# Reordering of ScalarE and VectorE work in the last layer's output projection and seven-product MLP rounds

A Trainium2 kernel in raw Bass, reviewed for correctness before it was run.

## The reference

~~~python
import jax, jax.numpy as jnp
from jax import lax
import numpy as np
D_MODEL = 1024
BATCH = 1
SEQ = 1024
DEPTH = 2
DEC_BATCH = 8
DEC_SEQ = 1
PAST_LEN = 2048
PAGE_SIZE = 128
N_MIXERS = 2
HEAD_DIM = 64
RWKV_HEADS = D_MODEL // HEAD_DIM
DECAY_LORA = 64
AAA_LORA = 64
GATE_LORA = 128
N_MIX_VEC = 6
ATT_HEADS = D_MODEL // HEAD_DIM
KV_HEADS = 4
GROUP = ATT_HEADS // KV_HEADS
WINDOW = 128
ATT_BLOCK = 128
ROPE_DIM = HEAD_DIM // 4
ROPE_THETA = 500000.0
D_FF = 4 * D_MODEL
N_RWKV = (DEPTH + N_MIXERS - 1) // N_MIXERS
N_ATTN = DEPTH // N_MIXERS
NORM_EPS = 1e-6
LNX_EPS = 64e-5
N_ADA = 6
kernel_name = 'rwkv7_swa_sink_hybrid_decode_step'
def rms_norm(x, g):
    xf = x.astype(jnp.float32)
    y = xf * lax.rsqrt(jnp.mean(xf * xf, axis=-1, keepdims=True) + NORM_EPS)
    return (y * g.astype(jnp.float32)).astype(x.dtype)
def ada_params(c, w, b):
    m = jax.nn.silu(c) @ w + b
    m = m.reshape(c.shape[0], N_ADA, 1, D_MODEL)
    return [m[:, i] for i in range(N_ADA)]
def pre_norm(x, g, shift, scale):
    return rms_norm(x, g) * (1 + scale) + shift
def rope_partial(x, pos):
    half = ROPE_DIM // 2
    inv_freq = ROPE_THETA ** (-jnp.arange(half, dtype=jnp.float32) / half)
    ang = pos.astype(jnp.float32)[:, None] * inv_freq[None, :]
    cos = jnp.cos(ang)[:, None, :]
    sin = jnp.sin(ang)[:, None, :]
    xf = x[..., :ROPE_DIM].astype(jnp.float32)
    x1, x2 = xf[..., :half], xf[..., half:]
    rot = jnp.concatenate([x1 * cos - x2 * sin, x2 * cos + x1 * sin], axis=-1).astype(x.dtype)
    return jnp.concatenate([rot, x[..., ROPE_DIM:]], axis=-1)
def sink_softmax(scores, sink):
    s = sink[:, :, None, None]
    m = jnp.maximum(jnp.max(scores, axis=-1, keepdims=True), s)
    p = jnp.exp(scores - m)
    return p / (jnp.sum(p, axis=-1, keepdims=True) + jnp.exp(s - m))
def sq_relu_mlp(h, w_up, w_down):
    return jnp.square(jax.nn.relu(h @ w_up)) @ w_down
def wkv7_step(state, inp):
    r_t, w_t, k_t, v_t, a_t, b_t = inp
    sa = jnp.einsum('bhij,bhj->bhi', state, a_t)
    state = (state * w_t[:, :, None, :] + sa[..., None] * b_t[:, :, None, :]
             + v_t[..., None] * k_t[:, :, None, :])
    y = jnp.einsum('bhij,bhj->bhi', state, r_t)
    return state, y
def rwkv7_time_mix(h, shift_prev, wkv_prev, mix, w_r, w_k, w_v, w_o, w0, w1, w2,
                   a0, a1, a2, g1, g2, k_k, k_a, r_k, lnx_g, lnx_b):
    B, S, D = h.shape
    H, N = RWKV_HEADS, HEAD_DIM
    f32 = jnp.float32
    prev = jnp.concatenate([shift_prev[:, None, :].astype(h.dtype), h[:, :-1]], axis=1)
    xx = prev - h
    xr, xw, xk, xv, xa, xg = [h + xx * mix[i] for i in range(N_MIX_VEC)]
    r = xr @ w_r
    k = xk @ w_k
    v = xv @ w_v
    w = -jax.nn.softplus(-(w0 + jnp.tanh(xw @ w1) @ w2)) - 0.5
    a = jax.nn.sigmoid(a0 + (xa @ a1) @ a2)
    g = jax.nn.sigmoid(xg @ g1) @ g2
    heads = lambda t: t.reshape(B, S, H, N).astype(f32)
    kk = heads(k * k_k)
    kk = kk / jnp.maximum(jnp.sqrt(jnp.sum(kk * kk, axis=-1, keepdims=True)), 1e-12)
    k = k * (1 + (a - 1) * k_a)
    r_h, k_h, v_h, a_h = heads(r), heads(k), heads(v), heads(a)
    decay = jnp.exp(-jnp.exp(heads(w)))
    seq_first = lambda t: jnp.moveaxis(t, 1, 0)
    xs = tuple(seq_first(t) for t in (r_h, decay, k_h, v_h, -kk, kk * a_h))
    state, y = lax.scan(wkv7_step, wkv_prev.astype(f32), xs)
    y = jnp.moveaxis(y, 0, 1)
    mu = jnp.mean(y, axis=-1, keepdims=True)
    var = jnp.mean(jnp.square(y - mu), axis=-1, keepdims=True)
    y = ((y - mu) * lax.rsqrt(var + LNX_EPS) * lnx_g.astype(f32).reshape(H, N)
         + lnx_b.astype(f32).reshape(H, N))
    bonus = jnp.sum(r_h * k_h * r_k.astype(f32), axis=-1, keepdims=True) * v_h
    out = ((y + bonus).reshape(B, S, D).astype(h.dtype) * g) @ w_o
    return out, h[:, -1], state.astype(wkv_prev.dtype)
def qkv_proj(h, w_qkv, b_qkv, pos):
    B, S, _ = h.shape
    qkv = h @ w_qkv + b_qkv
    nq, nk = ATT_HEADS * HEAD_DIM, KV_HEADS * HEAD_DIM
    q = qkv[..., :nq].reshape(B, S, ATT_HEADS, HEAD_DIM)
    k = qkv[..., nq:nq + nk].reshape(B, S, KV_HEADS, HEAD_DIM)
    v = qkv[..., nq + nk:].reshape(B, S, KV_HEADS, HEAD_DIM)
    return rope_partial(q, pos), rope_partial(k, pos), v
def swa_prompt(h, w_qkv, b_qkv, w_o, sink):
    B, S, _ = h.shape
    pos = jnp.arange(S, dtype=jnp.int32)
    q, k, v = qkv_proj(h, w_qkv, b_qkv, pos)
    nb = S // ATT_BLOCK
    qb = q.reshape(B, nb, ATT_BLOCK, KV_HEADS, GROUP, HEAD_DIM)
    kb = k.reshape(B, nb, ATT_BLOCK, KV_HEADS, HEAD_DIM)
    vb = v.reshape(B, nb, ATT_BLOCK, KV_HEADS, HEAD_DIM)
    def with_prev(t):
        prev = jnp.concatenate([jnp.zeros_like(t[:, :1]), t[:, :-1]], axis=1)
        return jnp.concatenate([prev, t], axis=2)
    kw, vw = with_prev(kb), with_prev(vb)
    scores = jnp.einsum('bnqkgd,bnskd->bnkgqs', qb, kw,
                        preferred_element_type=jnp.float32) * (HEAD_DIM ** -0.5)
    blk = jnp.arange(nb, dtype=jnp.int32)[:, None, None]
    qpos = blk * ATT_BLOCK + jnp.arange(ATT_BLOCK, dtype=jnp.int32)[None, :, None]
    kpos = (blk - 1) * ATT_BLOCK + jnp.arange(2 * ATT_BLOCK, dtype=jnp.int32)[None, None, :]
    mask = (kpos <= qpos) & (kpos >= qpos - WINDOW) & (kpos >= 0)
    scores = jnp.where(mask[None, :, None, None], scores, -jnp.inf)
    probs = sink_softmax(scores, sink.astype(jnp.float32).reshape(KV_HEADS, GROUP)).astype(h.dtype)
    o = jnp.einsum('bnkgqs,bnskd->bnqkgd', probs, vw).reshape(B, S, ATT_HEADS * HEAD_DIM)
    w_keep = min(WINDOW, S)
    return o @ w_o, k[:, S - w_keep:], v[:, S - w_keep:]
def swa_sample(h, k_buf, v_buf, w_qkv, b_qkv, w_o, sink):
    B, S, _ = h.shape
    W = k_buf.shape[1]
    qpos = PAST_LEN + jnp.arange(S, dtype=jnp.int32)
    q, k, v = qkv_proj(h, w_qkv, b_qkv, qpos)
    k_all = jnp.concatenate([k_buf.astype(k.dtype), k], axis=1)
    v_all = jnp.concatenate([v_buf.astype(v.dtype), v], axis=1)
    kpos = jnp.concatenate([PAST_LEN - W + jnp.arange(W, dtype=jnp.int32), qpos])
    mask = (kpos[None, :] <= qpos[:, None]) & (kpos[None, :] >= qpos[:, None] - WINDOW)
    qg = q.reshape(B, S, KV_HEADS, GROUP, HEAD_DIM)
    scores = jnp.einsum('bqkgd,bskd->bkgqs', qg, k_all,
                        preferred_element_type=jnp.float32) * (HEAD_DIM ** -0.5)
    scores = jnp.where(mask, scores, -jnp.inf)
    probs = sink_softmax(scores, sink.astype(jnp.float32).reshape(KV_HEADS, GROUP)).astype(h.dtype)
    o = jnp.einsum('bkgqs,bskd->bqkgd', probs, v_all).reshape(B, S, ATT_HEADS * HEAD_DIM)
    return o @ w_o, k_all[:, S:], v_all[:, S:]
def setup_inputs(seed: int = 0) -> dict:
    key = jax.random.key(seed)
    ks = iter(jax.random.split(key, 64))
    f32 = jnp.float32
    def nrm(shape, scale):
        return jax.random.normal(next(ks), shape, f32) * scale
    def uni(shape, lo, hi):
        return jax.random.uniform(next(ks), shape, f32, lo, hi)
    D, H, N = D_MODEL, RWKV_HEADS, HEAD_DIM
    w_buf = min(WINDOW, PAST_LEN)
    qkv_out = (ATT_HEADS + 2 * KV_HEADS) * HEAD_DIM
    return {
        'x_prompt': nrm((BATCH, SEQ, D), 1.0),
        'x_sample': nrm((DEC_BATCH, DEC_SEQ, D), 1.0),
        'c_prompt': nrm((BATCH, D), 1.0),
        'c_sample': nrm((DEC_BATCH, D), 1.0),
        'state_wkv': nrm((N_RWKV, DEC_BATCH, H, N, N), 0.3),
        'state_shift': nrm((N_RWKV, DEC_BATCH, D), 1.0),
        'cache_k': nrm((N_ATTN, DEC_BATCH, w_buf, KV_HEADS, HEAD_DIM), 1.0),
        'cache_v': nrm((N_ATTN, DEC_BATCH, w_buf, KV_HEADS, HEAD_DIM), 1.0),
        'norm1_g': 1.0 + nrm((DEPTH, D), 0.05),
        'norm2_g': 1.0 + nrm((DEPTH, D), 0.05),
        'ada_w': nrm((DEPTH, D, N_ADA * D), 0.5 * D ** -0.5),
        'ada_b': nrm((DEPTH, N_ADA * D), 0.02),
        'mlp_up': nrm((DEPTH, D, D_FF), D ** -0.5),
        'mlp_down': nrm((DEPTH, D_FF, D), D_FF ** -0.5),
        'final_g': 1.0 + nrm((D,), 0.05),
        'rw_mix': uni((N_RWKV, N_MIX_VEC, D), 0.0, 1.0),
        'rw_wr': nrm((N_RWKV, D, D), D ** -0.5),
        'rw_wk': nrm((N_RWKV, D, D), D ** -0.5),
        'rw_wv': nrm((N_RWKV, D, D), D ** -0.5),
        'rw_wo': nrm((N_RWKV, D, D), D ** -0.5),
        'rw_w0': uni((N_RWKV, D), -6.0, 1.0),
        'rw_w1': nrm((N_RWKV, D, DECAY_LORA), D ** -0.5),
        'rw_w2': nrm((N_RWKV, DECAY_LORA, D), 0.5 * DECAY_LORA ** -0.5),
        'rw_a0': nrm((N_RWKV, D), 0.5),
        'rw_a1': nrm((N_RWKV, D, AAA_LORA), D ** -0.5),
        'rw_a2': nrm((N_RWKV, AAA_LORA, D), 0.5 * AAA_LORA ** -0.5),
        'rw_g1': nrm((N_RWKV, D, GATE_LORA), D ** -0.5),
        'rw_g2': nrm((N_RWKV, GATE_LORA, D), GATE_LORA ** -0.5),
        'rw_kk': 0.85 + nrm((N_RWKV, D), 0.05),
        'rw_ka': 1.0 + nrm((N_RWKV, D), 0.05),
        'rw_rk': nrm((N_RWKV, H, N), 0.1),
        'rw_lnx_g': 1.0 + nrm((N_RWKV, D), 0.05),
        'rw_lnx_b': nrm((N_RWKV, D), 0.02),
        'at_wqkv': nrm((N_ATTN, D, qkv_out), D ** -0.5),
        'at_bqkv': nrm((N_ATTN, qkv_out), 0.02),
        'at_wo': nrm((N_ATTN, ATT_HEADS * HEAD_DIM, D), (ATT_HEADS * HEAD_DIM) ** -0.5),
        'at_sink': nrm((N_ATTN, ATT_HEADS), 1.0),
    }
def reference(x_prompt, x_sample, c_prompt, c_sample, state_wkv, state_shift, cache_k, cache_v,
              norm1_g, norm2_g, ada_w, ada_b, mlp_up, mlp_down, final_g,
              rw_mix, rw_wr, rw_wk, rw_wv, rw_wo, rw_w0, rw_w1, rw_w2, rw_a0, rw_a1, rw_a2,
              rw_g1, rw_g2, rw_kk, rw_ka, rw_rk, rw_lnx_g, rw_lnx_b,
              at_wqkv, at_bqkv, at_wo, at_sink):
    xp, xs = x_prompt, x_sample
    bp = xp.shape[0]
    wkv_p, wkv_s, sh_p, sh_s = [], [], [], []
    k_p, k_s, v_p, v_s = [], [], [], []
    for i in range(DEPTH):
        mp = ada_params(c_prompt, ada_w[i], ada_b[i])
        ms = ada_params(c_sample, ada_w[i], ada_b[i])
        hp = pre_norm(xp, norm1_g[i], mp[0], mp[1])
        hs = pre_norm(xs, norm1_g[i], ms[0], ms[1])
        j = i // N_MIXERS
        if i % N_MIXERS == 0:
            prm = (rw_mix[j], rw_wr[j], rw_wk[j], rw_wv[j], rw_wo[j], rw_w0[j], rw_w1[j], rw_w2[j],
                   rw_a0[j], rw_a1[j], rw_a2[j], rw_g1[j], rw_g2[j], rw_kk[j], rw_ka[j], rw_rk[j],
                   rw_lnx_g[j], rw_lnx_b[j])
            zero_shift = jnp.zeros((bp, D_MODEL), hp.dtype)
            zero_wkv = jnp.zeros((bp, RWKV_HEADS, HEAD_DIM, HEAD_DIM), hp.dtype)
            op, shift_new_p, wkv_new_p = rwkv7_time_mix(hp, zero_shift, zero_wkv, *prm)
            os_, shift_new_s, wkv_new_s = rwkv7_time_mix(hs, state_shift[j], state_wkv[j], *prm)
            sh_p.append(shift_new_p)
            wkv_p.append(wkv_new_p)
            sh_s.append(shift_new_s)
            wkv_s.append(wkv_new_s)
        else:
            op, kn_p, vn_p = swa_prompt(hp, at_wqkv[j], at_bqkv[j], at_wo[j], at_sink[j])
            os_, kn_s, vn_s = swa_sample(hs, cache_k[j], cache_v[j], at_wqkv[j], at_bqkv[j],
                                        at_wo[j], at_sink[j])
            k_p.append(kn_p)
            v_p.append(vn_p)
            k_s.append(kn_s)
            v_s.append(vn_s)
        xp = xp + mp[2] * op
        xs = xs + ms[2] * os_
        hp = pre_norm(xp, norm2_g[i], mp[3], mp[4])
        hs = pre_norm(xs, norm2_g[i], ms[3], ms[4])
        xp = xp + mp[5] * sq_relu_mlp(hp, mlp_up[i], mlp_down[i])
        xs = xs + ms[5] * sq_relu_mlp(hs, mlp_up[i], mlp_down[i])
    y_prompt = rms_norm(xp, final_g)
    y_sample = rms_norm(xs, final_g)
    return (y_prompt, y_sample, jnp.stack(wkv_p), jnp.stack(wkv_s), jnp.stack(sh_p), jnp.stack(sh_s),
            jnp.stack(k_p), jnp.stack(k_s), jnp.stack(v_p), jnp.stack(v_s))
_drawn_inputs = setup_inputs
def setup_inputs(seed=0):
    import zlib
    import numpy as np
    out = dict(_drawn_inputs(seed))
    spreads = {}
    factors = {'rw_lnx_g': 7.078, 'rw_lnx_b': 24.479, 'at_bqkv': 3.17, 'at_sink': 8.0}
    for name, (base, spread) in spreads.items():
        noise = np.random.default_rng([zlib.crc32(name.encode()), seed]).standard_normal(out[name].shape)
        drawn = base * np.exp(spread * noise) if base else spread * noise
        out[name] = __import__('jax').numpy.asarray(drawn.astype(out[name].dtype))
    for name, factor in factors.items():
        out[name] = (out[name] * factor).astype(out[name].dtype)
    return out
~~~

## The kernel before

This version passed the check below.

Parts that the change does not touch are left out, as marked.

~~~python
from contextlib import ExitStack, contextmanager
import numpy as np
import concourse.bass as bass
from concourse import mybir
F32 = mybir.dt.float32
F32R = mybir.dt.float32r
ALU = mybir.AluOpType
ACT = mybir.ActivationFunctionType
AX = mybir.AxisListType.X
D = 1024
DB = D // 128
SEQ = 1024
DEC = 8
NV = 1 + DEC
TOK = SEQ + DEC
NT = 3
TT = TOK // NT
HD = 64
HEADS = D // HD
C = 64
NCH = SEQ // C
Y_LAG = 3
Y_PAD = Y_LAG + 1
N_ADA = 6
FF_GROUPS = 4
KV = 4
WIN = 128
EPS = 1e-6
LNX_EPS = 64e-5
DECAY_SCALE = float(np.exp(-0.5))
SCALE = HD ** -0.5
PARAM_TABLES = [
# ... lines 33 to 36 left out
PARAM_AT = {}
# ... lines 38 to 42 left out
CONST_COLS = [("ident", 128), ("ones", 128), ("headsum", 128), ("lt", 64), ("le", 64), ("one64", 64), ("swap", 128)]
# ... lines 44 to 47 left out
CONST_N = _at
# ... lines 49 to 86 left out
class Net:
    def semaphore(self, name):
        self.sems.append(self.nc.alloc_semaphore(name=name))
# ... lines 90 to 101 left out
def build(nc, io):
    with ExitStack() as root:
        net = Net()
        net.nc, net.io, net.done = nc, io, []
        def sb(name, shape, dt=F32):
            return root.enter_context(nc.sbuf_tensor(name, shape, dt))
# ... lines 108 to 113 left out
        def scratch(name, shape):
            return nc.dram_tensor(name, shape, F32).ap()
# ... lines 116 to 125 left out
        with ExitStack() as high:
            panels = 2 * DB * 128
            high.enter_context(nc.sbuf_tensor("below", [128, nc.sbuf_bytes_remaining // 4 - 2 * panels - 6 * TT], F32))
            net.shared = high.enter_context(nc.sbuf_tensor("shared", [128, 6 * TT], F32))
            net.raw = high.enter_context(nc.sbuf_tensor("raw", [128, 2, DB, 128], F32))
            with ExitStack() as first:
                net.raw2 = first.enter_context(nc.sbuf_tensor("raw2", [128, 2, DB, 128], F32))
            net.wL = high.enter_context(nc.sbuf_tensor("wL", [128, 2, DB, 128], F32R))
        net.early = lambda q: [net.shared[:, (3 * q + i) * TT:(3 * q + i + 1) * TT] for i in range(3)]
        with ExitStack() as rwkv:
            def keep(name, shape, dt=F32):
                return rwkv.enter_context(nc.sbuf_tensor(name, shape, dt))
            net.sprev, net.pend, net.step_cols = keep("sprev", [128, DB, DEC]), keep("pend", [128, DB, NCH]), keep("step_cols", [128, DB, 5 * DEC])
            with ExitStack() as mixed:
                net.omix = mixed.enter_context(nc.sbuf_tensor("omix", [128, 48], F32))
                net.sprevH, net.sprevL = (mixed.enter_context(nc.sbuf_tensor(f"sprev{n}", [128, DB, DEC], F32R)) for n in "HL")
                with ExitStack() as under:
                    net.xrow = under.enter_context(nc.sbuf_tensor("x_rows", [128, DB, D], F32))
                    net.first_ring = under.enter_context(nc.sbuf_tensor("ada0_ring", [128, 4, Ada.GROUP], F32))
                net.XH, net.XL = (mixed.enter_context(nc.sbuf_tensor(f"hx{n}", [128, DB, 1 + TOK], F32R)) for n in "HL")
                net.HH, net.HL = net.XH[:, :, 1:1 + TOK], net.XL[:, :, 1:1 + TOK]
                with ExitStack() as lora:
                    with ExitStack() as first:
                        net.kraw = first.enter_context(nc.sbuf_tensor("kvr_raw", [128, 2, DB, 128], F32))
                        net.kwH, net.kwL = (first.enter_context(nc.sbuf_tensor(f"kvr_w{n}", [128, 2, DB, 128], F32R)) for n in "HL")
                    net.lwH, net.lwL = (lora.enter_context(nc.sbuf_tensor(f"lora_w{n}", [128, 2, DB, LORA], F32R)) for n in "HL")
                    with ExitStack() as first:
                        net.s_lateS = nc.alloc_semaphore(name="late_shift")
                        net.X = first.enter_context(nc.sbuf_tensor("X0", [128, DB, TOK], F32))
                        net.hx = first.enter_context(nc.sbuf_tensor("hx", [128, DB, 1 + TOK], F32))
                        with stage(net):
                            stage_front(net)
                    net.s_lateG = nc.alloc_semaphore(name="late_G")
                    with stage(net):
                        stage_loras(net)
                mixed.enter_context(nc.sbuf_tensor("kvr_weights", [128, 6 * DB * 128], F32))
                net.kvr_left = nc.sbuf_bytes_remaining
                with ExitStack() as first:
                    net.BK0 = first.enter_context(nc.sbuf_tensor("first_BK", [128, DB, 2, 2 * C], F32))
                    net.W0 = first.enter_context(nc.sbuf_tensor("first_W", [128, 2, DB, HD], F32))
                net.s_late, net.s_lateX = (nc.alloc_semaphore(name=n) for n in ("late", "late_X"))
                with stage(net):
                    stage_kvr(net)
            net.s_lateY = nc.alloc_semaphore(name="late_Y")
# ... lines 170 to 173 left out
        with ExitStack() as plain:
            one = [plain.enter_context(nc.sbuf_tensor(f"one{n}", [128, DB, TOK], F32R)) for n in "HL"]
            with ExitStack() as pair:
                two = [pair.enter_context(nc.sbuf_tensor(f"two{n}", [128, DB, TOK], F32R)) for n in "HL"]
# ... lines 178 to 190 left out
class Ada:
    GROUP = 2048
    def __init__(self, net, ctx, tag, slots=4, strips=1, strip=None, ring=None, acc=None, accT=None):
        nc = net.nc
        self.net, self.slots = net, slots
        sem = lambda name: net.semaphore(f"{tag}_{name}")
        self.ring = ctx.enter_context(nc.sbuf_tensor(f"{tag}_ring", [128, slots, self.GROUP], F32)) if ring is None else ring
        self.strips = [ctx.enter_context(nc.sbuf_tensor(f"{tag}_strip{i}", [128, 512], F32))[:] for i in range(strips)] if strip is None else [strip]
        self.acc = ctx.enter_context(nc.psum_tensor(f"{tag}_acc", [128, 512], F32)) if acc is None else acc
        self.accT = ctx.enter_context(nc.psum_tensor(f"{tag}_accT", [128, 4, 128], F32)) if accT is None else accT
# ... lines 201 to 259 left out
def stage_tail(net, layer):
# ... lines 261 to 269 left out
    LAST = (FF_GROUPS - 1) * DB
# ... lines 271 to 282 left out
    SPREAD = {1: (0,), 2: (1, 2), 3: (3,), 4: (4,), 5: (5,), 6: (6,), 7: (7,)}
    SQUEEZE = {(0, 1): (0, 1), (1, 0): (2, 3, 4, 5), (1, 1): (6, 7)}
    third = [slice(t * TT, (t + 1) * TT) for t in range(NT)]
    PROMPT = TT - DEC
# ... lines 287 to 289 left out
    ROWS = 3 * DB if layer == 0 else 0
    row_after = {2 + 18 * (i // DB) + 2 * (i % DB): i for i in range(ROWS)}
    strip_after, turn_after, turned_after, bias_after = ({at + 18 * g: g for g in range(ROWS // DB)} for at in (16, 17, 18, 19))
    with ExitStack() as ctx:
        def sb(name, shape, dt=F32):
            return ctx.enter_context(nc.sbuf_tensor(f"t{layer}_{name}", shape, dt))
        def sem(name):
            return net.semaphore(f"t{layer}_{name}")
        def bank(name):
            return ctx.enter_context(nc.psum_tensor(f"t{layer}_{name}", [128, 512], F32))
# ... lines 300 to 308 left out
        EARLY, HERE, OWN = (DB + 2, 0, 2) if layer == 0 else (0, 2, 2)
# ... lines 310 to 321 left out
        else:
# ... lines 323 to 326 left out
            TILES = [(i * 128, 128) for i in range(SEQ // 128)] + [(SEQ, DEC)]
        ident, ones = c_(net, "ident"), c_(net, "ones")
        PLACES = [[X[:, 3 * s + i, third[t]] for i in range(3)] for t, s in ((2, 0), (2, 1))] + [[gsq[:, i, :] for i in range(3)]]
# ... lines 330 to 545 left out
        def _(act):
# ... lines 547 to 615 left out
            def tile(i):
# ... lines 617 to 620 left out
                for h in range(2):
                    act.wait_ge(s_ft, 2 * i + h + 1)
                    if i or h:
                        act.wait_ge(s_fsq, 2 * i + h)
                    act.activation(fsq[0:n], spare[2 * s + h][0:n], ACT.Square, accum_out=ss[0:n, s, h:h + 1]).then_inc(s_fsq, 1)
# ... lines 626 to 897 left out
TQ = TOK // 4
PROLOGUE = 4
PAIRS = FF_GROUPS * DB // 2
FIRST, REST = ("P1", "P2"), ("P6", "P7", "P5", "P4", "P3")
PRODUCTS = FIRST + REST
QUADS = ("11", "22", "21", "12")
# ... lines 904 to 909 left out
def stage_last(net):
# ... lines 911 to 915 left out
    X, raw, wH, wL, shared = net.X, net.raw, net.wH, net.wL, net.shared
    rounds = mlp_rounds()
    R = len(rounds)
    jobs = [("o", m, q) for q in range(4) for m in range(DB)]
    weights, ends, mids, mid_bank = [], {}, [], {}
    def add_down(r, pair, ps, wide):
# ... lines 922 to 925 left out
        for n, (m, s) in enumerate(units):
            mid_bank[len(jobs)] = n
            ends["d", r, m // 2] = len(jobs)
            jobs.append(("d", r, m, pair, s))
    for r, (pair, ps, mid) in enumerate(rounds):
        for name in FIRST:
            weights.append(("p", r, name))
# ... lines 933 to 946 left out
    mids.append((len(jobs), len(jobs) + NT * DB))
    add_down(R, rounds[-1][0], (0, 1), True)
    weight_at = {what: w for w, what in enumerate(weights)}
    job_at = {what: u for u, what in enumerate(jobs)}
# ... lines 951 to 957 left out
    turn, before, piece_at = {}, {}, {}
    for r, (_, ps, _) in enumerate(rounds):
        for p in ps:
            before[r, p] = max((s for s in range(r) if p in rounds[s][1]), default=None)
            turn[r, p] = len(turn)
        for quad in QUADS[:2]:
# ... lines 964 to 968 left out
    PIECES = len(piece_at)
    quarter = [slice(q * TQ, (q + 1) * TQ) for q in range(4)]
    PROMPT = TQ - DEC
    ORDER = (0, 4, 1, 5, 2, 6, 3, 7)
    SPREAD = {1: (0,), 2: (1, 2), 3: (3,), 4: (4,), 5: (5,), 6: (6,), 7: (7,)}
    SUMS = {(2, 3): (0, 2), (2, 4): (2, 4), (2, 5): (4, 7), (2, 6): (7, 10), (2, 7): (10, 12), (3, 0): (12, 16)}
    LATER = 8 + 16 + 28
    fills = []
    for r in range(PROLOGUE):
        fills += [(r, "d", n, 1) for n in range(1, 2 * DB, 2) if r] + [(r, x, 0, n) for x, n in (("P6", 2 if r else 0), ("P7", 2), ("P5", 2), ("P3", 3))]
    step_at, s = {}, 0
    for i, (r, x, n, k) in enumerate(fills):
# ... lines 981 to 983 left out
    with ExitStack() as ctx:
        def sb(name, shape, dt=F32):
            return ctx.enter_context(nc.sbuf_tensor(f"t1_{name}", shape, dt))
        def sem(name):
            return net.semaphore(f"t1_{name}")
        def bank(name):
            return ctx.enter_context(nc.psum_tensor(f"t1_{name}", [128, 512], F32))
        with ExitStack() as under:
            area32 = [under.enter_context(nc.sbuf_tensor(f"t1_plain{i}", [128, n * TQ], F32)) for i, n in enumerate((56, 56, 20))]
# ... lines 993 to 997 left out
        TILES = [(i * 128, 128) for i in range(SEQ // 128)] + [(SEQ, DEC)]
# ... lines 999 to 1018 left out
        G = [area[2][:, 8 * low * TQ:(8 + 8 * low) * TQ].rearrange("p (k t) -> p k t", k=2) for low in range(2)]
# ... lines 1020 to 1031 left out
        UNIT = {"P1": 0, "P2": 1, "P6": 4, "P7": 0, "P5": 2, "P4": 3, "P3": 1}
# ... lines 1033 to 1048 left out
        def _(sp):
# ... lines 1050 to 1055 left out
            def load_up(r, half, second):
                n = 2 * half + second
                if r:
                    sp.wait_ge(s_low, weight_at["p", r - 1, ("P7", "P3", "P5", "P4")[n]] + 1)
                col = (2 * rounds[r][0] + half) * 128
                w = up[second * 512:second * 512 + 512, col:col + 128].rearrange("(k p) m -> p k m", p=128)
                sp.dma_start(raw_unit(n).rearrange("p (k m) -> p k m", k=4), w).then_inc(s_unit[n], 16)
            def load_down(r, i):
                pair = rounds[r - 1][0]
                if i == 0:
                    sp.wait_ge(s_low, weight_at["p", r - 1, "P6"] + 1)
# ... lines 1067 to 1106 left out
        def _(pool):
# ... lines 1108 to 1117 left out
            q11, q12, q21, q22, extra = (raw_unit(n) for n in range(5))
            for r, (_, _, mid) in enumerate(rounds):
                low(weight_at["p", r, "P1"])
                pool.wait_ge(s_unit[2], 16 * (r + 1))
# ... lines 1122 to 1142 left out
        def _(pe):
# ... lines 1144 to 1167 left out
            def product(u):
# ... lines 1169 to 1184 left out
                elif name == "P5":
                    out = acc[2 + p]
                    bank_free(r, 2 + p)
                elif name == "P4":
                    out = acc[p]
                    pe.wait_ge(s_u3, n + 1)
# ... lines 1191 to 1200 left out
            def hidden(u):
                _, r, m, _, (a, z) = jobs[u]
                w, n = weight_at["d", r, m // 2], mid_bank[u]
                s, ps = r - 1, rounds[r - 1][1]
                pe.wait_ge(s_low, w + 1)
                blocks = range(a // TQ, (z - 1) // TQ + 1)
# ... lines 1207 to 1249 left out
        def _(act):
            def out_high(m):
                if m >= 4:
                    act.wait_ge(s_oraw[m % 2], 16 * ((m - 4) // 2 + 1))
                act.activation(wo_place(m)[0], raw[:, m % 2], ACT.Copy).then_inc(s_ohigh, 1)
            def refill(u):
                for w in refill_at.get(u, ()):
                    what = weights[w]
                    act.wait_ge(s_done, u + 1)
                    if what[0] == "d":
                        act.wait_ge(s_unit[4 + what[2] % 2], 16 * (2 * (what[1] - 1) + what[2] // 2 + 1))
                    elif what[2] in ("P1", "P2", "P4"):
                        act.wait_ge(s_unit[UNIT[what[2]]], 16 * (what[1] + 1))
                    else:
                        act.wait_ge(s_wsum, 4 * what[1] + ("P7", "P5", "P6", "P3").index(what[2]) + 1)
                    act.activation(slot(w)[0], raw_unit(unit_of(what)), ACT.Copy).then_inc(s_high, 1)
            def prepare(q, b):
# ... lines 1267 to 1271 left out
                if m == 0:
                    if q >= 2:
                        act.wait_ge(s_one, q - 1)
                    act.activation(sums[q % 2], X[:, m, quarter[q]], ACT.Square).then_inc(s_first, 1)
                else:
                    if q * (DB - 1) + m > 1:
                        act.wait_ge(s_sum, q * (DB - 1) + m - 1)
                    act.activation(sq, X[:, m, quarter[q]], ACT.Square).then_inc(s_sq, 1)
            def roots(q):
                act.wait_ge(s_mean, q + 1)
                act.activation(rs[q % 2], rs[q % 2], ACT.Sqrt).then_inc(s_root, 1)
            def normed(q, k):
                b, n = ORDER[k], TQ if q < 3 else PROMPT
                x = plain_place(q, b)[:, 0:n]
                act.wait_ge(s_xn, q * DB + k + 1)
                act.activation(x, x, ACT.Identity, bias=shift[:, b, 0:1], scale=gain[:, b, 0:1]).then_inc(s_aff, 1)
            def combined_high(n):
                p, c, i = n // 28, n % 28 // 4, n % 4
                if c < 2:
                    act.wait_ge(s_aff, (2 * p + 1) * DB)
                elif c == 6:
                    act.wait_ge(s_aff, (2 * p + 2) * DB)
                    if p:
                        act.wait_ge(s_xs2, DB)
                else:
                    act.wait_ge(s_t, 16 * p + 4 * i + (3, 2, 1, 4)[c - 2])
                if p or c == 6:
                    act.wait_ge(s_done, 4 * DB)
                act.activation(combined(p, c, i, 0), combined(p, c, i, 1, area32), ACT.Copy).then_inc(s_ch, 1)
            def fill(r, x, n=0):
                if (r, x, n) in step_at:
                    i, a, z = step_at[r, x, n]
                    for s in range(a, z):
                        if s < DB:
                            normed(3, s)
                    for s in range(*step_of.get(i + 1, (0, 0))):
                        if s >= 24:
                            combined_high(28 + s - 24)
            def piece_high(r, p, quad):
                act.wait_ge(s_g, piece_at[r, p, quad] + 1)
                k, q = int(quad[0]) - 1, 2 * p + int(quad[1]) - 1
                act.activation(G[0][:, k, quarter[q]], tmp[p][{"11": 1, "22": 3, "21": 0, "12": 2}[quad]], ACT.Copy).then_inc(s_gh, 1)
            def first_copy(u):
                _, r, _, p = jobs[u]
                act.wait_ge(s_done, u + 1)
                if before[r, p] is not None:
                    act.wait_ge(s_gl, piece_at[before[r, p], p, "21"] + 1)
                act.activation(tmp[p][0], lead[p][:, 0:TQ], ACT.Copy).then_inc(s_p1, 1)
            def first_relu(u):
                _, r, _, p = jobs[u]
                act.wait_ge(s_done, u + 1)
                act.activation(tmp[p][1], lead[p][:, 0:TQ], ACT.Relu).then_inc(s_r11, 1)
            def tile(i):
                at, n = TILES[i]
                s = i % 2
                if i == 0:
                    act.wait_ge(s_gl, PIECES)
                if i >= 2:
                    act.wait_ge(s_fm, 2 * i - 2)
                for h in range(2):
                    act.wait_ge(s_ft, 2 * i + h + 1)
                    if i or h:
                        act.wait_ge(s_fsq, 2 * i + h)
                    act.activation(fsq[0:n], spare[2 * s + h][0:n], ACT.Square, accum_out=ss[0:n, s, h:h + 1]).then_inc(s_fsq, 1)
                act.wait_ge(s_fm, 2 * i + 2)
                act.activation(root[0:n, s:s + 1], root[0:n, s:s + 1], ACT.Sqrt).then_inc(s_froot, 1)
            for b in range(DB):
                prepare(0, b)
                if b in (3, 7):
                    out_high(2 + b // 4)
            for u in range(4 * DB):
                _, m, q = jobs[u]
                if q < 3:
                    prepare(q + 1, m)
                if q == 0 and m < 4:
                    out_high(4 + m)
                square(u, m, q)
                if q and m == 0:
                    roots(q - 1)
                if q:
                    for k in SPREAD.get(m, ()):
                        normed(q - 1, k)
                if q == 3:
                    for n in range(3 * m, 3 * m + 3):
                        combined_high(n)
                refill(u)
            for n in range(24, 28):
                combined_high(n)
            for u in range(4 * DB, len(jobs)):
                what = jobs[u]
                if what[0] == "p":
                    _, r, name, p = what
                    ps = rounds[r][1]
                    if name == "P1":
                        first_copy(u)
                    if name == "P2":
                        first_relu(u)
                    if name == "P6" and p == ps[-1]:
                        at, end = mids[r]
                        act.wait_ge(s_done, end if end > at else 4 * DB)
                        for x in ps:
                            piece_high(r, x, "11")
                        if r == 0:
                            roots(3)
                    if name == "P5" and p == ps[-1]:
                        for x in ps:
                            piece_high(r, x, "22")
                    if name == "P3":
                        piece_high(r, p, "21")
                        piece_high(r, p, "12")
                    refill(u)
                    if p == ps[-1]:
                        fill(r, name)
                else:
                    _, r, m, _, (a, _) = what
                    refill(u)
                    fill(r, "d", mid_bank[u])
                    if r == R:
                        t = a // TT
                        if t == 1 and m in (2, 5):
                            tile(m // 3)
                        if t == 2 and m in (2, 4, 6):
                            tile(1 + m // 2)
            for i in range(5, len(TILES)):
                tile(i)
        @block.vector
        def _(dve):
            def add_gated(u, out, gate, m, a, z, smps):
                dve.wait_ge(s_done, u + 1)
                e = min(z, SEQ)
                x = X[:, m, a:e]
                ins = dve.scalar_tensor_tensor(out=x, in0=out[:, 0:e - a], scalar=gate[:, m, 0:1], in1=x, op0=ALU.mult, op1=ALU.add)
                if z <= SEQ:
                    ins.then_inc(s_add, 1)
                    return
                dve.wait_ge(s_add, added[u] - 1)
                dve.tensor_tensor(smp[:], out[:, SEQ - a:z - a], gate[:, m, 1:NV], ALU.mult).then_inc(s_smp, 1)
                dve.wait_ge(s_smp, smps)
                dve.tensor_tensor(X[:, m, SEQ:TOK], X[:, m, SEQ:TOK], smp[:], ALU.add).then_inc(s_add, 1)
            def add_square(q, m):
                dve.wait_ge(s_sq, q * (DB - 1) + m)
                if m == 1:
                    dve.wait_ge(s_first, q + 1)
                else:
                    dve.wait_ge(s_sum, q * (DB - 1) + m - 1)
                dve.tensor_tensor(sums[q % 2], sums[q % 2], sq, ALU.add).then_inc(s_sum, 1)
            def mean(q):
                dve.wait_ge(s_one, q + 1)
                dve.tensor_scalar(rs[q % 2], spare[0][:, 0:TQ], 1.0 / D, EPS, ALU.mult, ALU.add).then_inc(s_mean, 1)
            def inverse(q):
                dve.wait_ge(s_root, q + 1)
                dve.reciprocal(rs[q % 2], rs[q % 2]).then_inc(s_rs, 1)
            def normalise(q, k):
                b = ORDER[k]
                x = plain_place(q, b)
                dve.wait_ge(s_rs, q + 1)
                if q >= 2:
                    dve.wait_ge(s_done, (q + 1) * DB)
                dve.tensor_tensor(x, X[:, b, quarter[q]], rs[q % 2], ALU.mult).then_inc(s_xn, 1)
                if q == 3:
                    dve.wait_ge(s_xn, q * DB + k + 1)
                    dve.tensor_tensor(x[:, PROMPT:TQ], x[:, PROMPT:TQ], gain[:, b, 1:NV], ALU.mult).then_inc(s_xs, 1)
                    dve.wait_ge(s_xs, k + 1)
                    dve.tensor_tensor(x[:, PROMPT:TQ], x[:, PROMPT:TQ], shift[:, b, 1:NV], ALU.add).then_inc(s_xs2, 1)
            def token_sum(n):
                p, i, j = n // 16, n % 16 // 4, n % 4
                b11, b21, t2, t3, t1, t4, b22 = (combined(p, c, i, 1, area32) for c in range(7))
                dve.wait_ge(s_aff, (2 * p + 1) * DB + 2 * i + 2)
                if p:
                    dve.wait_ge(s_xs2, 2 * i + 2)
                if j == 0:
                    ins = dve.tensor_tensor(t1, t3, b11, ALU.subtract)
                elif j == 1:
                    ins = dve.tensor_tensor(t3, b22, t3, ALU.subtract)
                elif j == 2:
                    dve.wait_ge(s_t, n - 1)
                    ins = dve.tensor_tensor(t2, b22, t1, ALU.subtract)
                else:
# ... lines 1450 to 1475 left out
            def relu_squared(x):
                dve.scalar_tensor_tensor(out=x, in0=x, scalar=0.0, in1=x, op0=ALU.max, op1=ALU.mult).then_inc(s_g, 1)
            def piece_low(r, p, quad):
                k, q = int(quad[0]) - 1, 2 * p + int(quad[1]) - 1
                dve.wait_ge(s_gh, piece_at[r, p, quad] + 1)
# ... lines 1481 to 1519 left out
                if i == 0:
                    dve.wait_ge(s_fg, 16)
                    dve.wait_ge(s_low, len(weights))
                dve.wait_ge(s_froot, i + 1)
                dve.reciprocal(m, m).then_inc(s_finv, 1)
                dve.wait_ge(s_finv, i + 1)
                if i >= 2:
                    dve.wait_ge(s_fout[s], 16 * (i // 2))
                rows = raw[0:n, s].rearrange("p k m -> p (k m)")
                for h in range(2):
                    c = slice(512 * h, 512 * h + 512)
                    dve.scalar_tensor_tensor(out=rows[:, c], in0=spare[2 * s + h][0:n], scalar=m, in1=fg[0:n, c], op0=ALU.mult, op1=ALU.mult).then_inc(s_fy, 1)
            for b in range(DB):
                prepared_low(0, b)
            smps = 0
            for u in range(4 * DB):
                _, m, q = jobs[u]
                if q and m == 0:
                    add_square(q - 1, DB - 1)
                if m == 0:
                    dve.wait_ge(s_x[q], 16)
                smps += q == 3
                add_gated(u, acc[u % 4], gates["o"], m, q * TQ, (q + 1) * TQ, smps)
                if q < 3:
                    prepared_low(q + 1, m)
                if m >= 2:
                    add_square(q, m - 1)
                if q and m == 0:
                    mean(q - 1)
                if q and m == 1:
                    inverse(q - 1)
                if q:
                    for k in SPREAD.get(m, ()):
                        normalise(q - 1, k)
                for n in range(*SUMS.get((q, m), (0, 0))):
                    token_sum(n)
                if q == 3:
                    for n in range(3 * m, 3 * m + 3):
                        combined_low(n)
            add_square(3, DB - 1)
            for n in range(24, 28):
                combined_low(n)
            for u in range(4 * DB, len(jobs)):
                what = jobs[u]
                if what[0] == "p":
                    _, r, name, p = what
                    ps = rounds[r][1]
                    if name == "P2":
                        squared_first(r, p)
                    if name == "P6":
                        after_p6(u)
                        if r == 0:
                            mean(3)
                    if name == "P7":
                        if p == ps[0]:
                            for x in ps:
                                piece_low(r, x, "11")
                        after_p7(u)
                        if r == 0:
                            inverse(3)
                    if name == "P5":
                        after_p5(u)
                        if p == ps[-1]:
                            for x in ps:
                                piece_low(r, x, "22")
                    if name == "P4":
                        after_p4(u)
                    if name == "P3":
                        after_p3(u)
                        piece_low(r, p, "21")
                        piece_low(r, p, "12")
                    if p == ps[-1]:
                        fill(r, name)
                else:
                    _, r, m, _, (a, z) = what
                    smps += z > SEQ
                    add_gated(u, acc[mid_bank[u] % 4], gates["d"], m, a, z, smps)
                    fill(r, "d", mid_bank[u])
                    if r == R:
                        t = a // TT
                        if t == 1 and m in (2, 5):
                            tile_mean(m // 3)
                            tile_out(m // 3)
                        if t == 2 and m in (2, 4, 6):
                            tile_mean(1 + m // 2)
                            tile_out(1 + m // 2)
            for i in range(5, len(TILES)):
                tile_mean(i)
                tile_out(i)
def row(scratch, b):
    return scratch[bass.ds(b, 1)].rearrange("a p t -> p (a t)")
class Tally:
    def __init__(self, eng, sem):
        self.eng, self.sem, self.n = eng, sem, 0
    def mark(self, ins):
        ins.then_inc(self.sem, 1)
        self.n += 1
        return self.n
    def need(self, n):
        self.eng.wait_ge(self.sem, n)
LORA = 256
LORA_AT = {"w": (0, 64, 1), "a": (64, 64, 4), "g": (128, 128, 5)}
def stage_front(net):
    nc, io = net.nc, net.io
    X, hx = net.X, net.hx
    with ExitStack() as ctx:
        def sb(name, shape, dt=F32):
            return ctx.enter_context(nc.sbuf_tensor(f"f_{name}", shape, dt))
        def sem(name):
            return net.semaphore(f"f_{name}")
        param_rows, junk = sb("param_rows", [128, 3, 128]), sb("junk", [128, D])
        cur, prev, rows = sb("cur", [128, DB, LORA]), sb("prev", [128, DB, LORA]), sb("shift_rows", [NV, D])
        ss, rs, diag = sb("ss", [128, DB + 1]), sb("rs", [128, DB + 1]), sb("diag", [128, DB + 1, 128])
        crow, csig, xsrow = hx[0:NV, 0, 0:D], hx[0:NV, 1, 0:D], hx[0:DEC, 2, 0:D]
        csil, xrow = net.csil, net.xrow
        tp = [ctx.enter_context(nc.psum_tensor(f"f_tp{i}", [128, DB, 128], F32)) for i in range(2)]
        wide = ctx.enter_context(nc.psum_tensor("f_wide", [128, NT, 512], F32))
        ada = Ada(net, ctx, "ada0", ring=net.first_ring, accT=tp[0][:, 0:4, :])
        s_const, s_param, s_c, s_xs, s_shift, s_w = sem("const"), sem("param"), sem("c"), sem("xs"), sem("shift"), sem("w")
        s_x = [sem(f"x{t}") for t in range(DB)]
        s_zero, s_sig, s_sil, s_csil = sem("zero"), sem("sig"), sem("sil"), sem("csil")
        s_tp, s_free, s_freeA = sem("tp"), sem("free"), sem("freeA")
        s_ss, s_ms, s_root, s_inv, s_diag, s_wide = sem("ss"), sem("ms"), sem("root"), sem("inv"), sem("diag"), sem("wide")
        s_omix, s_wp, s_wc, s_wh, s_wl, s_sph, s_spl = sem("omix"), sem("wp"), sem("wc"), sem("wh"), sem("wl"), sem("sph"), sem("spl")
        s_xn, s_pad0, s_gain, s_smp, s_hA, s_hD, s_hi, s_lo, s_pad = sem("xn"), sem("pad0"), sem("gain"), sem("smp"), sem("hA"), sem("hD"), sem("hi"), sem("lo"), sem("pad")
        s_last, s_lastc, s_out, s_hxs = sem("last"), sem("lastc"), sem("out"), sem("hxs")
        ident, ones = c_(net, "ident"), c_(net, "ones")
        turns = ["c", "xs", "shift", 0, 1, "param"] + list(range(2, DB))
        XS, SHIFT, PARAM = (turns.index(x) for x in ("xs", "shift", "param"))
        turn_of = {t: turns.index(t) for t in range(DB)}
        h_of = lambda b: hx[:, b, 1:1 + SEQ]
        shift = mod_part(net, 0, 0)
        gain = net.gain[:, 0]
        net.retire()
        block = ctx.enter_context(nc.Block())
        def made(eng, b):
            if b % 2:
                eng.wait_ge(s_hD, b // 2 + 1)
# ... lines 1658 to 1913 left out
class Blend:
    def __init__(self, net, ctx, tag, which, places):
        nc = net.nc
        self.net, self.which, self.places = net, which, places
        sem = lambda name: net.semaphore(f"{tag}_{name}")
        self.hx = ctx.enter_context(nc.sbuf_tensor(f"{tag}_hx", [128, 2, 1 + TOK], F32))
# ... lines 1920 to 1944 left out
def stage_loras(net):
    nc, io = net.nc, net.io
    with ExitStack() as ctx:
        def sb(name, shape, dt=F32):
            return ctx.enter_context(nc.sbuf_tensor(f"lora_{name}", shape, dt))
        def sem(name):
            return net.semaphore(f"lora_{name}")
# ... lines 1952 to 1956 left out
        acc = ctx.enter_context(nc.psum_tensor("lora_accg", [128, NT, 512], F32))
        ps = ctx.enter_context(nc.psum_tensor("lora_ps", [128, NT, 512], F32))
        pt = [ctx.enter_context(nc.psum_tensor(f"lora_pt{i}", [128, 512], F32)) for i in range(2)]
# ... lines 1960 to 2176 left out
def stage_kvr(net):
    nc, io = net.nc, net.io
    NP = 3 * DB
    V0, R0 = DB, 2 * DB
    with ExitStack() as ctx:
        def sb(name, shape, dt=F32):
            return ctx.enter_context(nc.sbuf_tensor(f"kvr_{name}", shape, dt))
        def sem(name):
            return net.semaphore(f"kvr_{name}")
# ... lines 2186 to 2189 left out
        R_AT = 15632
        with ExitStack() as first:
            first.enter_context(nc.sbuf_tensor("kvr_below_AR", [128, 12416], F32))
            net.AR_left = nc.sbuf_bytes_remaining
            net.AR0 = first.enter_context(nc.sbuf_tensor("first_AR", [128, DB, 2, 2, C], F32))
# ... lines 2195 to 2206 left out
        acc = ctx.enter_context(nc.psum_tensor("kvr_acc", [128, NT, 512], F32))
        ps = ctx.enter_context(nc.psum_tensor("kvr_ps", [128, NT, 512], F32))
        pM = ctx.enter_context(nc.psum_tensor("kvr_pM", [128, NCH, C], F32))
# ... lines 2210 to 2789 left out
class Samples:
    ROWS = HD // NCH
    LINKS = 9
    def __init__(self, net, ctx):
        nc = net.nc
        self.net = net
        def sb(name, shape):
            return ctx.enter_context(nc.sbuf_tensor(f"step_{name}", shape, F32))
        sem = lambda name: net.semaphore(f"step_{name}")
# ... lines 2799 to 2880 left out
def stage_scan(net):
    nc, io = net.nc, net.io
    Q = DB // 2
    BODY = 4
    with ExitStack() as ctx:
        def sb(name, shape, dt=F32):
            return ctx.enter_context(nc.sbuf_tensor(f"c_{name}", shape, dt))
        def sem(name):
            return net.semaphore(f"c_{name}")
        net.sems += [net.s_late, net.s_lateX]
        AR = [net.AR0, sb("AR1", [128, DB, 2, 2, C])]
        Z = sb("Z", [128, 2, 2, DB, C])
        W = [[net.W0, sb("W1", [128, 2, DB, HD])], [sb(f"W{n}", [128, 2, DB, HD]) for n in (2, 3)]]
        Gm = sb("Gm", [128, 2, 2, DB, 2, C])
        Gd = sb("Gd", [128, 2, DB, 2, HD])
        S, U = sb("S", [128, DB, HD]), sb("U", [128, DB, HD])
        Y = sb("Y", [128, BODY, Q, 128])
# ... lines 2898 to 2901 left out
        BK = [net.BK0, sb("BK1", [128, DB, 2, 2 * C])]
        ysq = sb("ysq", [128, Q * 2, HD])
        ym, yv, yi = (sb(n, [128, Q * 2]) for n in ("ym", "yv", "yi"))
        pU, pSA, pD, pY = (ctx.enter_context(nc.psum_tensor(f"c_p{n}", [128, DB, HD], F32)) for n in ("U", "A", "D", "Y"))
        pG = [ctx.enter_context(nc.psum_tensor(f"c_pG{h}", [128, 4, 2 * C], F32)) for h in range(2)]
        pK = [ctx.enter_context(nc.psum_tensor(f"c_pK{n}", [128, Q, 128], F32)) for n in range(2)]
# ... lines 2908 to 2925 left out
        LOADS, LOADS_V = 10, 5
# ... lines 2927 to 3227 left out
def stage_attention(net):
    nc, io = net.nc, net.io
    TILES = SEQ // 128
    STEPS = KV * TILES
    UNITS = DB * NT
    SLOTS = 3
    with ExitStack() as ctx:
        def sb(name, shape, dt=F32):
            return ctx.enter_context(nc.sbuf_tensor(f"a_{name}", shape, dt))
        def sem(name):
            return net.semaphore(f"a_{name}")
# ... lines 3239 to 3241 left out
        S, PT = sb("S", [128, SLOTS, 4, 257]), sb("PT", [128, 4, 2, 128])
# ... lines 3243 to 3246 left out
        KT = sb("KT", [128, 2, 2, 128])
# ... lines 3248 to 3252 left out
        pS = [ctx.enter_context(nc.psum_tensor(f"a_pS{i}", [128, 4, 256], F32)) for i in range(2)]
        pT = ctx.enter_context(nc.psum_tensor("a_pT", [128, 4, 2, 128], F32))
        pO = ctx.enter_context(nc.psum_tensor("a_pO", [128, 2, 128], F32))
        acc = ctx.enter_context(nc.psum_tensor("a_acc", [128, 512], F32))
# ... lines 3257 to 3270 left out
        LAST = KV - 1
# ... lines 3272 to 3667 left out
_OUTS = [("y_prompt", (1, SEQ, D)), ("y_sample", (DEC, 1, D)), ("wkv_prompt", (1, 1, HEADS, HD, HD)), ("wkv_sample", (1, DEC, HEADS, HD, HD)),
         ("shift_prompt", (1, 1, D)), ("shift_sample", (1, DEC, D)), ("k_prompt", (1, 1, WIN, KV, HD)), ("k_sample", (1, DEC, WIN, KV, HD)),
         ("v_prompt", (1, 1, WIN, KV, HD)), ("v_sample", (1, DEC, WIN, KV, HD))]
def layout(nc, inputs):
    arrays, io = {}, {}
    for name, a in {**inputs, **shape_constants()}.items():
        a = np.ascontiguousarray(a)
        arrays[f"in_{name}"] = a
        io[name] = nc.dram_tensor(f"in_{name}", a.shape, F32, kind="ExternalInput").ap()
    for name, shape in _OUTS:
        io["out_" + name] = nc.dram_tensor(f"out_{name}", shape, F32, kind="ExternalOutput").ap()
# ... lines 3679 to 3688 left out
~~~

## The change

The change retimes the ScalarE and VectorE instruction streams of `stage_last` so that high and low operand splits are made closer to when their inputs are ready. The high halves of the output weights follow the first quarter's preparation, and the combined token operands are split before the squares of the same step. In each MLP round the "21" piece is split as soon as P4 is finished. The last "12" piece is put behind the next round's first copy, so that ScalarE frees the P1 result sooner.

~~~diff
--- before.py
+++ after.py
@@ -1336,25 +1336,25 @@
                 act.wait_ge(s_fm, 2 * i + 2)
                 act.activation(root[0:n, s:s + 1], root[0:n, s:s + 1], ACT.Sqrt).then_inc(s_froot, 1)
             for b in range(DB):
                 prepare(0, b)
-                if b in (3, 7):
-                    out_high(2 + b // 4)
+            out_high(2)
+            out_high(3)
             for u in range(4 * DB):
                 _, m, q = jobs[u]
                 if q < 3:
                     prepare(q + 1, m)
                 if q == 0 and m < 4:
                     out_high(4 + m)
+                if q == 3:
+                    for n in range(3 * m, 3 * m + 3):
+                        combined_high(n)
                 square(u, m, q)
                 if q and m == 0:
                     roots(q - 1)
                 if q:
                     for k in SPREAD.get(m, ()):
                         normed(q - 1, k)
-                if q == 3:
-                    for n in range(3 * m, 3 * m + 3):
-                        combined_high(n)
                 refill(u)
             for n in range(24, 28):
                 combined_high(n)
             for u in range(4 * DB, len(jobs)):
@@ -1363,8 +1363,10 @@
                     _, r, name, p = what
                     ps = rounds[r][1]
                     if name == "P1":
                         first_copy(u)
+                        if r and p == ps[0]:
+                            piece_high(r - 1, rounds[r - 1][1][-1], "12")
                     if name == "P2":
                         first_relu(u)
                     if name == "P6" and p == ps[-1]:
                         at, end = mids[r]
@@ -1375,10 +1377,11 @@
                             roots(3)
                     if name == "P5" and p == ps[-1]:
                         for x in ps:
                             piece_high(r, x, "22")
-                    if name == "P3":
+                    if name == "P4":
                         piece_high(r, p, "21")
+                    if name == "P3" and (p != ps[-1] or r == R - 1):
                         piece_high(r, p, "12")
                     refill(u)
                     if p == ps[-1]:
                         fill(r, name)
@@ -1584,10 +1587,10 @@
                                 piece_low(r, x, "22")
                     if name == "P4":
                         after_p4(u)
                     if name == "P3":
+                        piece_low(r, p, "21")
                         after_p3(u)
-                        piece_low(r, p, "21")
                         piece_low(r, p, "12")
                     if p == ps[-1]:
                         fill(r, name)
                 else:
~~~

## The check

The check is the build for the chip, then a run in the instruction-level simulator with its race detector on. The run must end, and the outputs must be finite and agree with the reference within bounds. The ways it can end:

A. it passes
B. a data race: two accesses to the same memory (SBUF, PSUM or DRAM) that nothing orders, a PSUM bank conflict among them
C. a semaphore race: a wait that different increments can meet, or an increment or clear that is not ordered with a wait and can change what the wait sees
D. deadlock or hang: instructions wait on each other for ever, whether the build finds the cycle, the simulator stops, or the run times out
E. NaN or inf turns up in an output or on the way
F. wrong values: finite, but they differ from the reference by more than the check allows
G. a read of memory that was never written or still holds another tile's data, or an access out of bounds
H. the build refuses the kernel: no space, an operand or instruction that the hardware rules do not allow, or a check of the builder such as low-precision accumulation
I. the chip stops the program with an error

## The review, before the run

**1. The postponed "12" piece against the prologue fills (least trusted).** Two engines meet at the end of a round.

ScalarE at the last P3 of a round skips the piece, because `if name == "P3" and (p != ps[-1] or r == R - 1)` is false. It then runs `refill(u)` and `fill(r, name)`. The piece now comes only at the next round's P1, through `piece_high(r - 1, rounds[r - 1][1][-1], "12")`.

VectorE at the same job runs `piece_low(r, p, "21")`, `after_p3(u)` and `piece_low(r, p, "12")`, and only then `fill(r, name)`. `piece_low` begins with `dve.wait_ge(s_gh, piece_at[r, p, quad] + 1)`.

The fills couple the engines in the other direction. `fills` for r = 0 is P6:0, P7:2, P5:2, P3:3, so `fill(0, "P3")` should cover steps 4, 5 and 6. All are below DB, so ScalarE calls `normed(3, 4)`. That waits `act.wait_ge(s_xn, q * DB + k + 1)`, which is 29.

- `s_xn` is raised only by `normalise`. Quarters 0 to 2 give 24, and steps 0 to 3 at P7 and P5 give 28.
- The 29th comes from `normalise(3, 4)`. That belongs to VectorE's own `fill(0, "P3")`, behind `piece_low(0, p, "12")`.
- If round 0 has one token half, its pieces are 11, 22, 21, 12, so that wait needs `s_gh` ≥ 4. ScalarE has issued three. With two halves it is 8 against 7.

ScalarE waits for 29 on `s_xn`, and VectorE waits for the "12" increment that stands behind ScalarE's wait. Neither can move. Before the change, ScalarE issued "12" ahead of `fill`, so the cycle did not exist.

VectorE's `fill` body is left out. It could escape only by normalising a step ahead. That would put `normalise(3, 0)` at P6, before `inverse(3)` at P7 of round 0, and its wait on `s_rs` ≥ 4 would have hung the earlier version.

**2. Order of `s_gh` in rounds with two halves.** `piece_at` is not changed. If jobs run P4(0), P4(1), P3(0), P3(1), ScalarE now splits 21(0), 21(1), 12(0), while VectorE still takes 21(0), 12(0). With half-major numbering, 21(1) could satisfy the wait for 12(0), which would be a race. If P4 and P3 alternate per half, the orders agree. The hidden lines decide this. Single-half rounds cannot show it, and the stall in round 0 comes earlier.

**3. `combined_high` before `square`.** For n = 0..23, p is 0 and c is at most 5, so there is no `s_done` wait in it.
- The move drops the implied completion of job 24 + m. `square(23)` should still cover every job of quarters 0 to 2.
- A conflict needs the destination to overlap an operand of job 24 + m itself, such as one weight panel. The placement is hidden, so some race risk remains.
- `s_aff` is 16 when quarter 3 starts, against the 8 needed.
- At m = 3 the waits reach `s_t` ≥ 15. VectorE supplies this at (3, 0) from `SUMS[(3, 0)] = (12, 16)`, which does not need the moved square. No cycle is visible here.

**4. `out_high(2)` and `out_high(3)`.** They keep their order and count on `s_ohigh`, and they have no wait for m < 4. Only `out_high(2)` comes later.

**5. "21" moved to P4 and before `after_p3`.** This is sound if the "21" relu-square is in `after_p4`. `tmp[p][0]` is still protected in `first_copy` by its `s_gl` wait on "21".

**6. Total counts.** Each piece is still issued once. The last round keeps its "12" at P3, so `s_gl` ≥ PIECES could be reached if the streams ran.

**7. Shapes, dtypes and numerics.** No operand, bank or arithmetic changes, and every instruction has the same form as before.

Chances: A 6%, B 8%, C 1%, D 82%, E 0.5%, F 1%, G 1%, H 0.3%, I 0.2%.

Forecast: D.

## The result

The version deadlocked.

~~~text
DeadlockException: Deadlock detected!
simulate(): machine quiescent with 34 timeline(s) still parked — deadlock:
  core 0 I-22632: parked on SemWait { wait: SyncWait { sync_type: semaphore, id: 113, ant_name: Some("t1_low"), wait_mode: sem_ge_imm, wait_value: Some(13), wait_reg: None }, receive_overhead_ns: 0 }
  core 0 I-22999: parked on SemWait { wait: SyncWait { sync_type: semaphore, id: 112, ant_name: Some("t1_high"), wait_mode: sem_ge_imm, wait_value: Some(12), wait_reg: None }, receive_overhead_ns: 35 }
  core 0 I-23001: parked on DeviceAcquire { device: Engine { engine: Pool, component: WAIT_STAGE }, role: OTHER, parts: DeviceParts { mask: 65535, mode: 0 } }
  core 0 I-24813: parked on DeviceAcquire { device: Engine { engine: PE, component: WAIT_STAGE }, role: OTHER, parts: DeviceParts { mask: 65535, mode: 0 } }
  core 0 I-24813: parked on SemWait { wait: SyncWait { sync_type: semaphore, id: 137, ant_name: Some("t1_p1"), wait_mode: sem_ge_imm, wait_value: Some(2), wait_reg: None }, receive_overhead_ns: 29 }
  core 0 I-24814: parked on DeviceAcquire { device: Engine { engine: PE, component: WAIT_STAGE }, role: OTHER, parts: DeviceParts { mask: 65535, mode: 0 } }
  core 0 I-24815: parked on DeviceAcquire { device: Engine { engine: PE, component: WAIT_STAGE }, role: OTHER, parts: DeviceParts { mask: 65535, mode: 0 } }
  core 0 I-24816: parked on DeviceAcquire { device: Engine { engine: PE, component: WAIT_STAGE }, role: OTHER, parts: DeviceParts { mask: 65535, mode: 0 } }
  core 0 I-24817: parked on DeviceAcquire { device: Engine { engine: PE, component: WAIT_STAGE }, role: OTHER, parts: DeviceParts { mask: 65535, mode: 0 } }
  core 0 I-24818: parked on DeviceAcquire { device: Engine { engine: PE, component: WAIT_STAGE }, role: OTHER, parts: DeviceParts { mask: 65535, mode: 0 } }
  core 0 I-24819: parked on DeviceAcquire { device: Engine { engine: PE, component: WAIT_STAGE }, role: OTHER, parts: DeviceParts { mask: 65535, mode: 0 } }
  core 0 I-24820: parked on DeviceAcquire { device: Engine { engine: PE, component: WAIT_STAGE }, role: OTHER, parts: DeviceParts { mask: 65535, mode: 0 } }
  core 0 I-32177: parked on SemWait { wait: SyncWait { sync_type: semaphore, id: 131, 
~~~

## The repair

A later version passed the same check. Against the failing version:

~~~diff
--- before.py
+++ after.py
@@ -1584,21 +1584,22 @@
                         after_p5(u)
                         if p == ps[-1]:
                             for x in ps:
                                 piece_low(r, x, "22")
                     if name == "P4":
                         after_p4(u)
                     if name == "P3":
                         piece_low(r, p, "21")
                         after_p3(u)
-                        piece_low(r, p, "12")
                     if p == ps[-1]:
                         fill(r, name)
+                    if name == "P3":
+                        piece_low(r, p, "12")
                 else:
                     _, r, m, _, (a, z) = what
                     smps += z > SEQ
                     add_gated(u, acc[mid_bank[u] % 4], gates["d"], m, a, z, smps)
                     fill(r, "d", mid_bank[u])
                     if r == R:
                         t = a // TT
                         if t == 1 and m in (2, 5):
                             tile_mean(m // 3)
~~~

## Why

The fault lies between two engines at the end of a round. It comes from one line that the change altered together with one that it left in place.

On ScalarE the new test is `if name == "P3" and (p != ps[-1] or r == R - 1):`. The last half of every round but the final one now skips its "12" piece at P3. That piece is issued in the next round's P1 branch by `piece_high(r - 1, rounds[r - 1][1][-1], "12")`, after `first_copy(u)`. Before it, in program order, ScalarE runs the rest of the P3 job, including `fill(r, name)`.

On VectorE the "12" piece stays at P3: `piece_low(r, p, "12")`, then `fill(r, name)`. `piece_low` starts with `dve.wait_ge(s_gh, piece_at[r, p, quad] + 1)`.

Count it out for round 0. The `fills` list gives 0 steps at P6, 2 at P7, 2 at P5 and 3 at P3. Reading the left-out lines 981 to 983 as a running sum, P3 covers steps 4 to 6.

- ScalarE's first step there is `normed(3, 4)`, which waits `act.wait_ge(s_xn, q * DB + k + 1)`, which is 29.
- Quarters 0 to 2 give 24 increments of `s_xn`, and steps 0 to 3 of the last quarter give 28.
- The 29th comes from `normalise(3, 4)` in VectorE's P3 fill, which stands behind `piece_low(0, p, "12")`.
- That `piece_low` needs the "12" increment of `s_gh`, which ScalarE issues only behind its own P3 fill.

Each engine's next instruction waits for one that the other holds later in its order. Neither can move.

The message fits. One parked wait is on `t1_p1` with value 2. `s_p1` is raised by `first_copy`, so ScalarE has made at most one such copy. With a single token half in round 0, the second copy belongs to round 1's P1, just past the point where ScalarE stops. The wait on `t1_high` 12 fits later `refill` calls that ScalarE does not reach, because it raises `s_high` there. The wait on `t1_low` 13 fits if the left-out code raises `s_low` behind `s_high`. On this reading they are consequences, not the cycle.

The repair removes `piece_low(r, p, "12")` from its place before `fill(r, name)` and puts `if name == "P3":` with `piece_low(r, p, "12")` after it. That is its whole content. The only work the piece now lets past is VectorE's fill, so that fill held what ScalarE needed. The normalise steps now come first, ScalarE finishes its fill, reaches the next P1 and issues "12", and VectorE's wait is met. For a half that is not the last, no fill runs, so its order is unchanged.

This is a cure. No wait, count or address was altered, and for the last half of every round but the final one both engines now place the fill before "12".

The later version keeps the rest of the change and passes: `combined_high` before `square`, the grouped `out_high` calls, "21" at P4, and `piece_low` of "21" before `after_p3`. None of these caused the failure.

The evidence does not print the parked `s_gh` and `s_xn` waits by name, as the output breaks off at semaphore 131. VectorE's fill and `mlp_rounds` are left out, so the exact step and the single half in round 0 are inferred.

## On a chip

Yes, a chip would hang too: the cycle is an unsatisfiable set of semaphore waits, which the Trainium skill's page "Debugging Trainium Hangs" lists among the kernel-level causes of hangs, and the run would be expected to end in a timeout. That page and the order of the printed code support this. No run on a chip is shown.

## The review in hindsight

The review forecast the right letter and named the cycle that the repair breaks. The deciding step was to follow the postponed piece past `fill(r, name)` on ScalarE and set it against VectorE, where `piece_low(r, p, "12")` still came first. It then counted `s_xn`: 28 available against 29 needed.

It also tested the escape through the left-out body of VectorE's fill. Normalising a step ahead would have put a wait on `s_rs` before `inverse(3)`, and the earlier version would have hung.

Its side doubts, the order of `s_gh` with two halves and the move of `combined_high` before `square`, were marked as resting on hidden lines. The later version keeps both and passes, so the check found no fault in either. No real flaw stands out in the argument.

## What to carry to other kernels

When one half of a producer and consumer pair is moved later on one engine, list everything it now stands behind, and check whether any of that waits for work the other engine does after the matching wait. Filler work shared by two engines is part of this order even when it has nothing to do with the moved value. Total counts can balance while the order is a cycle, as here, so compare the two streams in program order. Moving the consumer behind the same filler work was enough here.
